# A change to a kernel

A Trainium2 kernel in raw Bass. Each change is traced through the code before it is run; then its result is given, and at the end why.

## The inputs

From the reference program:

~~~python
D_MODEL = 1024
BATCH = 1
SEQ = 1024
DEPTH = 1
CHUNK = 64
Q_BLOCK = 128
HEAD_DIM = D_MODEL // 16
NEG_INF = -1e30
H_A = 4
H_IDX = 4
D_IDX = HEAD_DIM // 2
TOPK_MAX = 256
H_B = 4
CONV_K = 4
H_C = 4
N_PREV_CHUNKS = 8
MAX_REL_PAST = 128
N_REL = CHUNK + MAX_REL_PAST
H_D = 4
DQ_D = HEAD_DIM // 2
W_A = H_A * HEAD_DIM
W_B = H_B * HEAD_DIM
W_C = H_C * HEAD_DIM
W_D = H_D * 2 * DQ_D
W_BRANCH = W_A
N_BRANCH = 4
COL_SIZES = (W_A, W_A, W_A, H_IDX * D_IDX, D_IDX, H_IDX,
             W_B, W_B, W_B, H_B, H_B, W_B,
             W_C, W_C, W_C,
             W_D, W_D, W_D)
C_IN = sum(COL_SIZES)
N_GROUPS = 4
EXPERTS_PER_GROUP = 8
N_EXPERTS = N_GROUPS * EXPERTS_PER_GROUP
TOP_K_INNER = 2
F_EXPERT = D_MODEL // 2
MOE_BLOCK = 128
kernel_name = 'hybrid_gated_dsa_mlstm_band_diffattn_hmoe'
_drawn_inputs = setup_inputs
def setup_inputs(seed: int = 0) -> dict:
    key = jax.random.key(seed)
    ks = jax.random.split(key, 24)
    f32 = jnp.float32
    nl = DEPTH
    def nrm(k, shape, scale):
        return jax.random.normal(k, shape, f32) * scale
    return {
        'x': nrm(ks[0], (BATCH, SEQ, D_MODEL), 1.0),
        'norm_mix_g': 1.0 + nrm(ks[1], (nl, D_MODEL), 0.01),
        'w_in': nrm(ks[2], (nl, D_MODEL, C_IN), D_MODEL ** -0.5),
        'conv_w': nrm(ks[3], (nl, CONV_K, 2 * W_B), CONV_K ** -0.5),
        'conv_b': nrm(ks[4], (nl, 2 * W_B), 0.01),
        'mlstm_i_bias': nrm(ks[5], (nl, H_B), 0.1),
        'mlstm_f_bias': jnp.linspace(3.0, 6.0, H_B, dtype=f32)[None, :] + nrm(ks[6], (nl, H_B), 0.1),
        'mlstm_norm_g': 1.0 + nrm(ks[7], (nl, W_B), 0.01),
        'relpos_bias': nrm(ks[8], (nl, H_C, N_REL), 0.1),
        'diff_lambda': nrm(ks[9], (nl, 4, DQ_D), 0.1),
        'diff_norm_g': 1.0 + nrm(ks[10], (nl, W_D), 0.01),
        'w_branch': nrm(ks[11], (nl, N_BRANCH, W_BRANCH, D_MODEL), W_BRANCH ** -0.5),
        'w_gate': nrm(ks[12], (nl, D_MODEL, N_BRANCH * D_MODEL), D_MODEL ** -0.5),
        'w_out': nrm(ks[13], (nl, D_MODEL, D_MODEL), (N_BRANCH * D_MODEL) ** -0.5),
        'norm_ffn_g': 1.0 + nrm(ks[14], (nl, D_MODEL), 0.01),
        'router_group_w': nrm(ks[15], (nl, D_MODEL, N_GROUPS), D_MODEL ** -0.5),
        'router_group_b': nrm(ks[16], (nl, N_GROUPS), 0.01),
        'router_expert_w': nrm(ks[17], (nl, D_MODEL, N_EXPERTS), D_MODEL ** -0.5),
        'router_expert_b': nrm(ks[18], (nl, N_EXPERTS), 0.01),
        'expert_w1': nrm(ks[19], (nl, N_EXPERTS, D_MODEL, F_EXPERT), D_MODEL ** -0.5),
        'expert_w3': nrm(ks[20], (nl, N_EXPERTS, D_MODEL, F_EXPERT), D_MODEL ** -0.5),
        'expert_w2': nrm(ks[21], (nl, N_EXPERTS, F_EXPERT, D_MODEL), F_EXPERT ** -0.5),
        'final_norm_g': 1.0 + nrm(ks[22], (D_MODEL,), 0.01),
    }
def setup_inputs(seed=0):
    import zlib
    import numpy as np
    out = dict(_drawn_inputs(seed))
    spreads = {}
    factors = {'norm_mix_g': 2.824,
     'conv_b': 27.349,
     'mlstm_i_bias': 64.0,
     'mlstm_norm_g': 45.869,
     'relpos_bias': 8.0,
     'diff_lambda': 4.0,
     'diff_norm_g': 27.688,
     'router_group_b': 31.801,
     'router_expert_b': 11.526,
     'final_norm_g': 31.862,
     'norm_ffn_g': 5.579}
    for name, (base, spread) in spreads.items():
        noise = np.random.default_rng([zlib.crc32(name.encode()), seed]).standard_normal(out[name].shape)
        drawn = base * np.exp(spread * noise) if base else spread * noise
        out[name] = jnp.asarray(drawn.astype(out[name].dtype))
    for name, factor in factors.items():
        out[name] = (out[name] * factor).astype(out[name].dtype)
    return out
~~~

## The kernel

This version passes the check below. Parts that the changes do not touch are left out, as marked.

~~~python
from contextlib import ExitStack
import concourse.bass as bass
from concourse import mybir
F32 = mybir.dt.float32
F32R = mybir.dt.float32r
I32 = mybir.dt.int32
U32 = mybir.dt.uint32
ALU = mybir.AluOpType
ACT = mybir.ActivationFunctionType
AX = mybir.AxisListType
P = 128
SEQ = 1024
DM = 1024
NT = SEQ // P
KC = DM // P
CH = 64
HD = 64
NH = 4
W = NH * HD
DI = 32
TOPK = 256
EPS = 1e-6
# ... lines 23 to 25 left out
BAND = 640
GW = W + 3 * NH
# ... lines 28 to 47 left out
def chained(eng, chain):
    sem, count = chain
    def link(ins):
        count[0] += 1
        ins.then_inc(sem, 1)
        eng.wait_ge(sem, count[0])
    return link
def build(nc, a):
    ctx = ExitStack()
    with ctx:
        first = 16512
        ctx.enter_context(nc.sbuf_tensor("sbuf_room", [P, 207 * 256], F32))
        def sb(name, shape, at_kb, dt=F32):
            return nc.alloc_sbuf_tensor_at(name, shape, dt, offset=first + int(at_kb * KB))
        early = []
        def sem(name):
            return nc.alloc_semaphore(name=name)
# ... lines 65 to 70 left out
        s.sb, s.sem, s.dram = sb, sem, dram
        s.dve_chain, s.act_chain, s.pool_chain = ((sem(n), [0]) for n in ("dve_chain", "act_chain", "pool_chain"))
        s.psum = ctx.enter_context(nc.psum_tensor("psum", [P, 8, 512], F32))
        s.ident = sb("ident", [P, P], 204)
        s.h_hi, s.h_lo = sb("h_hi", [P, KC, SEQ], 0, F32R), sb("h_lo", [P, KC, SEQ], 32, F32R)
# ... lines 76 to 78 left out
        s.oB = sb("oB", [P, NT, W], 112.25)
        s.g12 = sb("g12", [P, NT, 3 * NH], 122.25)
# ... lines 81 to 87 left out
        s.w_lo = [sb(f"w_lo{i}", [P, KC, P], 171.25 + 4 * i, F32R) for i in range(2)]
        s.w_hi = [sb(f"w_hi_{i}", [P, KC, P], 179.25 + 4 * i, F32R) for i in range(2)]
# ... lines 90 to 100 left out
        def split_high(act, i):
            act.wait_ge(s.w_in[i % 2], 16 * (i // 2 + 1))
            nc.scalar.activation(s.w_hi[i % 2][:, :, :], s.w[i % 2][:, :, :], ACT.Copy).then_inc(s.w_high_done, 1)
        def split_low(dve, i):
            dve.wait_ge(s.w_high_done, i + 1)
            nc.vector.tensor_tensor(s.w_lo[i % 2][:, :, :], s.w[i % 2][:, :, :], s.w_hi[i % 2][:, :, :].bitcast(F32),
                                    ALU.subtract).then_inc(s.w_low_done, 1)
        s.after_tile, s.load_w, s.split_high, s.split_low = after_tile, load_w, split_high, split_low
        half_steps = [(b, k) for b in range(2, NT) for k in range(2 * TOPK // 8)]
        taken = [0]
        def select(link, count):
            for b, k in half_steps[taken[0]:taken[0] + count]:
# ... lines 113 to 121 left out
        s.h2_rows = dram("h2_rows", [SEQ, DM])
# ... lines 123 to 126 left out
        s.ys = dram("ys", [SLOTS, DM])
        s.y_stored = [sem(f"y_stored{i}") for i in range(2)]
        s.x_in = [sem(f"x_in{i}") for i in range(NT)]
        s.squared = sem("squared")
        s.wb = [sb(f"wbr{i}", [P, 4, 2, P], 192 + 4 * i) for i in range(2)]
        s.sem = early_sem
        project(nc, a, s)
        attend(nc, a, s)
        s.sem = late_sem = sem
# ... lines 136 to 142 left out
        s.x2 = [sb(f"x2_{t}", [P, DM], 32 + 4 * t) for t in range(NT)]
# ... lines 144 to 149 left out
        s.wd = [[sb(f"wd{j}_{q}", [P, 2, DM], 128 + 16 * j + 8 * q) for q in range(2)] for j in range(2)]
# ... lines 151 to 159 left out
        s.sem = fresh_sem
        mix(nc, a, s)
        route(nc, a, s)
        s.sem = late_sem
# ... lines 164 to 166 left out
def project(nc, a, s):
    sb, sem, psum = s.sb, s.sem, s.psum
    xs = sb("xs", [P, NT, DM], 64)
    w12, w12_lo = sb("w12", [P, KC, GW], 139.25), sb("w12_lo", [P, KC, GW], 139.25, F32R)
    w12_hi = sb("w12_hi", [P, KC, GW], 147.75, F32R)
    wv, wv_lo = sb("wv", [P, KC, 512], 139.25), sb("wv_lo", [P, KC, 512], 139.25, F32R)
    wv_hi = sb("wv_hi", [P, KC, 512], 155.25, F32R)
    tile_buf = [sb(f"tile_buf{i}", [P, SEQ], 139.25 + 4 * i) for i in range(4)]
    v_buf = [sb(f"v_buf{i}", [P, 2 * W], 187.25 + 2 * i) for i in range(2)]
    idx_qk = sb("idx_qk", [P, 2, SEQ], 88.25)
# ... lines 177 to 183 stand in the diff
    conv = sb("conv", [P, 4, 5], 205.5)
    eps = sb("eps", [P, 1], 205.875)
    one = sb("one", [NH, 1], 205.9375)
    far = sb("far", [P, NH, 768], 122.75)
    rel = sb("rel", [P, NH, N_REL], 134.75)
    x_in = s.x_in
    small_in, rel_in, far_ready, far_out = sem("small_in"), sem("rel_in"), sem("far_ready"), sem("far_out")
    w12_in, w12_high, w12_low = sem("w12_in"), sem("w12_high"), sem("w12_low")
# ... lines 192 to 198 stand in the diff
    soft_ready, rows_done = sem("soft_ready"), sem("rows_done")
    idx_proj_taken = sem("idx_proj_taken")
    idx_ready, idx_taken, relu_used = sem("idx_ready"), sem("idx_taken"), sem("relu_used")
# ... lines 202 to 209 left out
    def tile_home(i):
        first = i - i % 2
        return kept[first][:, i % 2, :]
    def spill_place(i):
        kind, slot = (0, i - T_QC) if i < T_QA else (1, i - T_QA)
        return s.spill[kind, :, slot * SEQ:(slot + 1) * SEQ]
# ... lines 216 to 228 stand in the diff
            sp.dma_start(s.shifted, far[:, :, :]).then_inc(far_out, 16)
            sp.wait_ge(tok_ready, NT)
            sp.dma_start(wv[:, :, :], a["w_V"][0]).then_inc(wv_in, 16)
# ... lines 232 to 234 left out
            sp.wait_ge(tok_ready, 2 * NT)
# ... lines 236 to 239 left out
            for t in range(NT):
                sp.wait_ge(tok_taken, 2 * NT + t + 1)
                for kind in range(2):
                    at = 4 * SEQ + t * W
                    sp.dma_start(s.spill[1 - kind, :, at:at + W], v_buf[t % 2][:, kind * W:(kind + 1) * W]
# ... lines 245 to 251 left out
            for k in range(2):
                sp.wait_ge(v_stored[k], 32 * NT // 2)
            for k in range(4):
# ... lines 255 to 268 stand in the diff
            pool.tensor_copy(far[:, :, 0:511], rel[:, :, 0:1].to_broadcast([P, NH, 511]))
            pool.tensor_copy(far[:, :, 511:511 + N_REL], rel[:, :, :])
            pool.tensor_copy(far[:, :, 511 + N_REL:768],
                             rel[:, :, N_REL - 1:N_REL].to_broadcast([P, NH, 768 - 511 - N_REL])).then_inc(far_ready, 1)
            pool.wait_ge(xT_ready, 2 * KC)
            pool.memset(s.vB[:, :, :, HD:HD + 1], 1.0).then_inc(const_ready, 1)
# ... lines 275 to 310 stand in the diff
            link(nc.scalar.activation(rows[1][:, :], psum[0:NH, 6:8, :].rearrange("p a b -> p (a b)"),
                                      ACT.Identity, bias=ifb[:, 1:2]))
            link(nc.scalar.activation(rows[2][:, :], rows[1][:, :], ACT.Abs))
            link(nc.scalar.activation(rows[2][:, :], rows[2][:, :], ACT.Exp, scale=-1.0))
            nc.scalar.activation(rows[2][:, :], rows[2][:, :], ACT.Ln, bias=one[:, 0:1]).then_inc(soft_ready, 1)
            def v_high(c):
                act.wait_ge(wv_in, 16 * (c + 1))
                for q in range(4):
                    nc.scalar.activation(wv_hi[:, 2 * q:2 * q + 2, :], wv[:, 2 * q:2 * q + 2, :],
                                         ACT.Copy).then_inc(wv_high, 1)
            v_high(0)
            for n in range(4):
                s.after_tile(act, n // 2)
                nc.scalar.activation(idx_qk[:, n // 2, (n % 2) * 512:(n % 2 + 1) * 512], psum[:, n, :],
                                     ACT.Copy).then_inc(idx_proj_taken, 1)
            s.split_high(act, 2)
            n = 0
            for b in idx_blocks:
                for h in range(NH):
# ... lines 330 to 332 left out
                    k = 4 + 2 * (n % 2)
                    nc.scalar.activation(relu[n % 2][:, 0:width(b)],
                                         psum[:, k:k + 2, :].rearrange("p a b -> p (a b)")[:, 0:width(b)],
# ... lines 336 to 342 stand in the diff
                        nc.scalar.activation(s.vB[:, t, :, 0:HD],
                                             psum[:, t % 4, 0:W].rearrange("p (h d) -> p h d", d=HD), ACT.Copy)
                        nc.scalar.activation(s.v2[:, t, :], psum[:, t % 4, W:2 * W], ACT.Copy).then_inc(tok_taken, 1)
                    n += 1
            act.wait_ge(gate_cols, 1)
            nc.scalar.activation(s.a_tok[:, :, :], psum[:, 4, 0:NT * NH].rearrange("p (t h) -> p t h", h=NH),
                                 ACT.Copy).then_inc(gate_cols_taken, 1)
# ... lines 350 to 352 left out
            def tile_out(i):
                s.after_tile(act, i)
                bank = 4 + 2 * ((i + 1) % 2)
# ... lines 356 to 363 left out
                nc.scalar.activation(dst, psum[:, bank:bank + 2, :].rearrange("p a b -> p (a b)"),
                                     ACT.Copy).then_inc(proj_taken, 1)
                s.split_high(act, i + 2)
            def conv_sig(n):
                act.wait_ge(conv_ready, n + 1)
                nc.scalar.activation(relu[n % 2][:, :], conv_y[n % 2][:, :], ACT.Sigmoid).then_inc(sig_ready, 1)
            def v_out(t):
                act.wait_ge(tok_ready, 2 * NT + t + 1)
                if t >= 2:
                    act.wait_ge(v_stored[t % 2], 32 * (t // 2))
                nc.scalar.activation(v_buf[t % 2][:, :], psum[:, t % 4, :], ACT.Copy).then_inc(tok_taken, 1)
# ... lines 375 to 386 left out
        def _(dve):
# ... lines 388 to 399 left out
                ins.then_inc(conv_ready, 1)
            def silu(n):
                dve.wait_ge(sig_ready, n + 1)
# ... lines 403 to 431 stand in the diff
                for q in range(4):
                    dve.wait_ge(wv_high, 4 * c + q + 1)
                    nc.vector.tensor_tensor(wv_lo[:, 2 * q:2 * q + 2, :], wv[:, 2 * q:2 * q + 2, :],
                                            wv_hi[:, 2 * q:2 * q + 2, :].bitcast(F32), ALU.subtract).then_inc(wv_low, 1)
# ... lines 436 to 438 left out
            link(nc.vector.tensor_tensor(rows[1][:, :], rows[1][:, :], rows[2][:, :], ALU.subtract))
# ... lines 440 to 442 left out
            link(nc.vector.tensor_tensor(rows[0][:, :], rows[0][:, :], rows[2][:, :], ALU.subtract))
# ... lines 444 to 446 left out
            nc.vector.tensor_tensor(rows[1][:, :], s.negm[:, :], rows[2][:, :],
                                    ALU.subtract).then_inc(rows_done, 1)
# ... lines 449 to 451 left out
            for b in idx_blocks:
                wd = width(b)
                sc = s.sel[:, SEL_AT[b]:SEL_AT[b] + wd]
                for h in range(NH):
                    dve.wait_ge(idx_taken, n + 1)
                    wi = s.g12[:, b, h:h + 1]
                    if h == 0:
                        ins = nc.vector.tensor_scalar(sc, relu[n % 2][:, 0:wd], wi, None, ALU.mult)
                    else:
                        ins = nc.vector.scalar_tensor_tensor(out=sc, in0=relu[n % 2][:, 0:wd], scalar=wi, in1=sc,
# ... lines 462 to 480 left out
            for i in range(T_QC, NTT):
                s.split_low(dve, i + 2)
                s.select(link, 10)
# ... lines 484 to 514 stand in the diff
                    ins = nc.tensor.transpose(psum[0:NH, 4 + 2 * g + t // 4, (t % 4) * P:(t % 4 + 1) * P],
                                              s.g12[:, t, NH * (g + 1):NH * (g + 2)], s.ident[:, :])
                ins.then_inc(gate_rows, 1)
            def tile(i, bank):
                pe.wait_ge(s.w_low_done, i + 1)
                for h in range(2):
                    for k in range(KC):
                        for r, (w, x) in enumerate(((s.w_hi[i % 2], s.h_hi), (s.w_hi[i % 2], s.h_lo),
                                                    (s.w_lo[i % 2], s.h_hi))):
                            ins = nc.tensor.matmul(psum[:, bank + h, :], w[:, k, :], x[:, k, h * 512:(h + 1) * 512],
# ... lines 525 to 531 left out
            for b in idx_blocks:
                wd = width(b)
                for h in range(NH):
# ... lines 535 to 541 left out
                    ins.then_inc(idx_ready, 1)
                    if n == 0:
                        pe.wait_ge(wv_low, 4)
# ... lines 545 to 551 stand in the diff
            for g in range(2):
                for t in range(NT):
                    at = (g * NT + t) * NH
                    ins = nc.tensor.transpose(psum[:, 4, at:at + NH], rows[g][:, t * P:(t + 1) * P],
                                              s.ident[0:NH, 0:NH])
# ... lines 557 to 564 left out
                tile(i, 4 + 2 * ((i + 1) % 2))
            for i in range(T_QB, T_QC):
                proj(i)
# ... lines 568 to 574 stand in the diff
    sb, sem, psum = s.sb, s.sem, s.psum
    pbuf = [sb(f"pbuf{i}", [P, SEQ], 139.25 + 4 * i) for i in range(4)]
    pt = [sb(f"pt{i}", [P, 512], 155.25 + 2 * i) for i in range(4)]
    sq = sb("sq", [P, NT * NH, HD], 163.25)
    kt = sb("kt", [P, NT, W], 139.25)
# ... lines 580 to 586 left out
    bias = sb("bias", [P, NH, BAND], 112.25)
    mask01 = sb("mask01", [P, 3 * P], 202)
    zeros = sb("zeros", [CAP, DM], 191.25)
# ... lines 590 to 593 left out
    gainB = sb("gainB", [P, W], 197.25)
    gainD = sb("gainD", [P, W], 198.25)
# ... lines 596 to 601 left out
    eps = sb("eps2", [P, 1], 205.875)
# ... lines 603 to 666 left out
    with nc.Block() as block:
        @block.sync
        def _(sp):
            sp.dma_start(gainB[:, :], a["g_mlstm"].partition_broadcast(P)).then_inc(loads_in, 16)
            sp.dma_start(gainD[:, :], a["g_diff"].partition_broadcast(P)).then_inc(loads_in, 16)
            sp.dma_start(lam_in[:, :, :], a["lam"].partition_broadcast(P)).then_inc(loads_in, 16)
# ... lines 673 to 680 left out
            for k in range(2 * NGT):
# ... lines 682 to 687 left out
                if k == 2:
                    sp.wait_ge(zeros_ready, 1)
                    sp.dma_start(s.ys[NE * CAP:SLOTS, :].rearrange("(b p) n -> p b n", p=CAP),
                                 zeros[:, :].unsqueeze(1).to_broadcast([CAP, N_OV, DM])).then_inc(s.y_stored[1], 16)
# ... lines 692 to 717 left out
        def _(pool):
            link = chained(pool, s.pool_chain)
            pool.memset(eps[:, :], EPS).then_inc(aneg_ready, 1)
# ... lines 721 to 753 left out
            pool.tensor_tensor(yy, yy, s.oB[:, :, :].rearrange("p t (c n) -> p c t n", c=2), ALU.mult).then_inc(y_ready, 1)
# ... lines 755 to 757 left out
            pool.memset(bias[CH:P, :, 0:CH], NEG).then_inc(band_ready, 1)
# ... lines 759 to 763 left out
        def _(act):
            link = chained(act, s.act_chain)
            for n in range(NT // 2):
                act.wait_ge(prep_ready, n + 2)
                nc.scalar.activation(kt[:, 2 * n:2 * n + 2, :].rearrange("p t n -> p (t n)"),
                                     psum[:, KT_BANKS[n], :], ACT.Copy).then_inc(prep_taken, 1)
# ... lines 770 to 776 left out
            def root(n):
# ... lines 778 to 780 left out
                nc.scalar.activation(ms[kind][:, :], sq[:, :, 0:1].rearrange("p n o -> p (n o)"), ACT.Sqrt,
                                     bias=eps[:, 0:1], scale=1.0 / HD).then_inc(roots, 1)
            def gate_store(k):
# ... lines 784 to 786 left out
                nc.scalar.activation(gate_out[k % 2][:, :], psum[:, 7, :], ACT.Copy).then_inc(gate_taken, 1)
            at, m = 0, 0
            for u in range(NU + 1):
# ... lines 790 to 801 left out
                def diff_exp(r):
                    nc.scalar.activation(pbuf[bufs(u)[r]][:, 0:wd], slot_cols(r, wd), ACT.Exp,
                                         bias=stat[:, u % 4, 2 + r:3 + r], scale=DI ** -0.5,
                                         accum_out=sums[:, b % 2, h, r:r + 1]).then_inc(exp_done, 1)
                if kind == "D":
                    diff_exp(0)
                elif kind:
                    buf = pbuf[bufs(u)[0]][:, 0:wd]
                    nc.scalar.activation(buf, buf, ACT.Exp, bias=stat[:, u % 4, 0:1], scale=-1.0,
                                         accum_out=sums[:, b % 2, h, 0:1]).then_inc(exp_done, 1)
# ... lines 812 to 817 left out
                while u and at < len(groups) and (isinstance(groups[at][0], str) or groups[at][0] < u):
# ... lines 819 to 829 left out
                    nc.scalar.activation(dst, src, ACT.Copy).then_inc(pt_copied, 1)
# ... lines 831 to 839 left out
        def _(dve):
# ... lines 841 to 857 left out
            nc.vector.tensor_tensor(decay[:, 2, 1:NT, :], ends[:, 0, 1:NT, :], ends[:, 0, 0:NT - 1, :],
                                    ALU.subtract).then_inc(b_arg, 1)
# ... lines 860 to 930 left out
            for u in range(NU + 3):
# ... lines 932 to 981 left out
                if u == 3:
                    dve.wait_ge(roots, 1)
                    nc.vector.reciprocal(ms["B"][:, :], ms["B"][:, :]).then_inc(inverse, 1)
                if u == NB + 7:
                    dve.wait_ge(roots, 2)
                    nc.vector.reciprocal(ms["D"][:, :], ms["D"][:, :]).then_inc(inverse, 1)
# ... lines 988 to 1151 left out
def mix(nc, a, s):
    sb, sem, psum = s.sb, s.sem, s.psum
# ... lines 1154 to 1178 left out
    with nc.Block() as block:
# ... lines 1180 to 1200 left out
        def _(pe):
            for c, (d, m) in enumerate(steps):
# ... lines 1203 to 1209 left out
                for h in range(2):
                    cols = slice(h * 512, (h + 1) * 512)
# ... lines 1212 to 1217 left out
        def _(act):
            def high_b(d):
                if d >= 2:
                    act.wait_ge(wb_in[d % 2], 16 * (d // 2))
                nc.scalar.activation(wb_hi[d % 2][:, :, :, :], wb[d % 2][:, :, :, :], ACT.Copy).then_inc(wb_high, 1)
            def high_mix(d):
                act.wait_ge(mixed, d + 1)
                nc.scalar.activation(mix_hi[:, d, :], mixT[:, d, :], ACT.Copy).then_inc(mix_high, 1)
# ... lines 1226 to 1285 left out
def route(nc, a, s):
    sb, sem, psum = s.sb, s.sem, s.psum
    NBLK = NE + N_OV
    w_out, w_lo = s.w_out, sb("w_out_lo", [P, KC, DM], 64, F32R)
    w_hi = sb("w_out_hi", [P, KC, DM], 0, F32R)
# ... lines 1291 to 1293 left out
    gain = sb("gain2", [P, DM], 160)
# ... lines 1295 to 1298 left out
    ssq, rms = sb("ssq2", [P, NT], 201.5), sb("rms2", [P, NT], 201.5625)
    eps = sb("eps4", [P, 1], 201.625)
# ... lines 1301 to 1317 left out
    rw_in, gain_in = sem("rw_in"), sem("gain_in")
# ... lines 1319 to 1322 left out
    const_ready = sem("const_ready4")
    soft_in, soft_out, assigned, counted = sem("soft_in"), sem("soft_out"), sem("assigned"), sem("counted")
    hot_ready, hot_used = sem("hot_ready"), sem("hot_used")
    with nc.Block() as block:
        @block.sync
        def _(sp):
            for t in range(NT):
                sp.dma_start(s.x2[t][:, :], a["x"][t * P:(t + 1) * P, :]).then_inc(s.x_in[t], 16)
            sp.dma_start(gain[:, :], a["g_ffn"].partition_broadcast(P)).then_inc(gain_in, 16)
            sp.dma_start(rw[:, :, :], a["w_router"]).then_inc(rw_in, 16)
            sp.dma_start(rb[:, :], a["b_router"].partition_broadcast(P)).then_inc(rw_in, 16)
# ... lines 1334 to 1345 left out
        def _(pool):
            link = chained(pool, s.pool_chain)
            pool.memset(eps[:, :], EPS).then_inc(const_ready, 1)
            link(pool.memset(triu[:, :], 1.0))
            pool.affine_select(out=triu[:, :], in_=triu[:, :], compare_op=ALU.is_gt, fill=0.0, base=0,
                               pattern=[[1, P]], channel_multiplier=-1).then_inc(const_ready, 1)
            pool.memset(ones[:, :], 1.0).then_inc(const_ready, 1)
# ... lines 1353 to 1358 left out
            pool.iota(tok_id[:, :], pattern=[[P, NT]], base=0, channel_multiplier=1, **exact).then_inc(const_ready, 1)
        @block.scalar
        def _(act):
            for h, k in halves:
                act.wait_ge(s.w_out_in[h], 16)
                cols = slice(h * 512, (h + 1) * 512)
                nc.scalar.activation(w_hi[:, k:k + 2, cols], w_out[:, k:k + 2, cols], ACT.Copy).then_inc(w_high, 1)
            for t in range(NT):
                act.wait_ge(const_ready, 4)
                act.wait_ge(summed, t + 1)
                nc.scalar.activation(rms[:, t:t + 1], ssq[:, t:t + 1], ACT.Sqrt, bias=eps[:, 0:1],
                                     scale=1.0 / DM).then_inc(rooted, 1)
                for h in range(2):
# ... lines 1372 to 1374 left out
                    nc.scalar.activation(h2T[t % 2][:, 4 * h:4 * h + 4, :].rearrange("p c n -> p (c n)"),
                                         psum[:, 4 + h, :], ACT.Copy).then_inc(h2T_taken, 1)
# ... lines 1377 to 1381 left out
        def _(dve):
            link = chained(dve, s.dve_chain)
            for i, (h, k) in enumerate(halves):
                dve.wait_ge(w_high, i + 1)
                cols = slice(h * 512, (h + 1) * 512)
                nc.vector.tensor_tensor(w_lo[:, k:k + 2, cols], w_out[:, k:k + 2, cols],
                                        w_hi[:, k:k + 2, cols].bitcast(F32), ALU.subtract).then_inc(w_low, 1)
            dve.wait_ge(gain_in, 16)
            for t in range(NT):
                dve.wait_ge(out_ready, t + 1)
                dve.wait_ge(s.x_in[t], 32)
# ... lines 1393 to 1395 left out
                nc.vector.engine_nop().then_inc(x2_ready, 1)
# ... lines 1397 to 1425 left out
            nc.vector.tensor_tensor(g_d[:, :, :], lgg, spread(v[:, 0, :], NG), ALU.subtract).then_inc(soft_in, 1)
# ... lines 1427 to 1438 left out
            nc.vector.tensor_tensor(v[:, 5, :], v[:, 4, :], v[:, 3, :], ALU.subtract).then_inc(soft_in, 1)
# ... lines 1440 to 1444 left out
            nc.vector.engine_nop().then_inc(assigned, 1)
# ... lines 1446 to 1499 left out
        def _(pe):
            def project_out(t):
                if t >= 2:
                    pe.wait_ge(x2_ready, t - 1)
                for h in range(2):
                    for k in range(KC):
                        if t == 0 and k % 2 == 0:
                            pe.wait_ge(w_low, halves.index((h, k)) + 1)
                        toks, cols = slice(t * P, (t + 1) * P), slice(h * 512, (h + 1) * 512)
# ... lines 1509 to 1534 left out
            pe.wait_ge(const_ready, 4)
# ... lines 1536 to 1544 left out
def experts(nc, a, s):
    sb, sem, psum = s.sb, s.sem, s.psum
# ... lines 1547 to 1549 left out
    w_hi = [sb(f"w_hi{i}", [P, 2048], 160 + 8 * i, F32R) for i in range(4)]
# ... lines 1551 to 1560 left out
    xT_ready, xT_high, xT_low = sem("xT_ready5"), sem("xT_high"), sem("xT_low")
# ... lines 1562 to 1608 left out
    with nc.Block() as block:
# ... lines 1610 to 1636 left out
        def _(pool):
# ... lines 1638 to 1641 left out
            def body(i, j, start, last):
                if not isinstance(i, int) or i > 0:
                    pool.wait_ge(xT_ready, i * 2 + (j - 1))
# ... lines 1645 to 1661 left out
        def _(pe):
# ... lines 1663 to 1687 left out
            def body(i, j, start, last):
                if start:
                    pe.wait_ge(xg_in[0], 16)
                    x_transposes(0).then_inc(xT_ready, 1)
# ... lines 1692 to 1694 left out
                if not last:
                    pe.wait_ge(xg_in[1 - j], i * 16 + (16 + 16 * j))
                    x_transposes(1 - j).then_inc(xT_ready, 1)
# ... lines 1698 to 1727 left out
        def _(act):
            def high_a(i, j, q, used=None):
# ... lines 1730 to 1733 left out
                nc.scalar.activation(hi_a(j, q).rearrange("p c m n -> p (c m n)"),
                                     wa[j][q][:, :, :, :].rearrange("p c m n -> p (c m n)"),
                                     ACT.Copy).then_inc(a_high, 1)
            def high_b(i, j, q, used):
# ... lines 1738 to 1740 left out
                nc.scalar.activation(hi_b(j, q).rearrange("p f n -> p (f n)"),
                                     wb[j][q][:, :, :].rearrange("p f n -> p (f n)"), ACT.Copy).then_inc(b_high, 1)
            def x_high(i, j, first):
                act.wait_ge(xT_ready, i * 2 + (j + 1))
                if not first:
                    act.wait_ge(a_used, i * 8 + (4 * j - 4))
                nc.scalar.activation(x_flat(xT_hi[j]), x_banks(), ACT.Copy).then_inc(xT_high, 1)
            def y_out(i, j, first):
# ... lines 1749 to 1751 left out
                nc.scalar.activation(yo[j][:, :], y_banks().rearrange("p a b -> p (a b)"), ACT.Copy).then_inc(y_taken, 1)
                act.wait_ge(y_taken, i * 2 + (j + 1))
                act.dma_start(s.ys[bass.ds((i * 2 + j) * CAP, CAP), :], yo[j][:, :]).then_inc(y_stored[j], 16)
            def body(i, j, start, last):
# ... lines 1756 to 1767 left out
                nc.scalar.activation(act_[:, :], psum[0:CAP, UP, :], ACT.Sigmoid).then_inc(glu_ready, 1)
# ... lines 1769 to 1777 left out
                nc.scalar.activation(h_flat(hT_hi), h_bank(), ACT.Copy).then_inc(hT_high, 1)
# ... lines 1779 to 1787 left out
            def body(b):
                act.wait_ge(ov["xT"], b + 1)
                nc.scalar.activation(x_flat(xT_ov), x_banks(), ACT.Copy).then_inc(ov["xT_taken"], 1)
                act.wait_ge(ov["up"], b + 1)
                nc.scalar.activation(act_[:, :], psum[0:CAP, UP, :], ACT.Sigmoid).then_inc(ov["glu"], 1)
                act.wait_ge(ov["hT"], b + 1)
                nc.scalar.activation(h_flat(hT_ov), h_bank(), ACT.Copy).then_inc(ov["hT_taken"], 1)
                act.wait_ge(ov["y"], b + 1)
                nc.scalar.activation(yo[0][:, :], y_banks().rearrange("p a b -> p (a b)"),
                                     ACT.Copy).then_inc(ov["y_taken"], 1)
# ... lines 1798 to 1801 left out
        def _(dve):
# ... lines 1803 to 1806 left out
            def low_a(i, j, q):
                dve.wait_ge(a_high, i * 8 + (4 * j + q + 1))
                nc.vector.tensor_tensor(wa_lo[j][q][:, :, :, :].rearrange("p c m n -> p (c m n)"),
                                        wa[j][q][:, :, :, :].rearrange("p c m n -> p (c m n)"),
                                        hi_a(j, q).rearrange("p c m n -> p (c m n)").bitcast(F32),
                                        ALU.subtract).then_inc(a_low, 1)
            def low_b(i, j, q):
                dve.wait_ge(b_high, i * 4 + (2 * j + q + 1))
                nc.vector.tensor_tensor(wb_lo[j][q][:, :, :].rearrange("p f n -> p (f n)"),
                                        wb[j][q][:, :, :].rearrange("p f n -> p (f n)"),
                                        hi_b(j, q).rearrange("p f n -> p (f n)").bitcast(F32),
                                        ALU.subtract).then_inc(b_low, 1)
            def x_low(i, j):
                dve.wait_ge(xT_high, i * 2 + (j + 1))
                nc.vector.tensor_tensor(x_flat(xT_lo[j]), x_banks(), x_flat(xT_hi[j]).bitcast(F32),
                                        ALU.subtract).then_inc(xT_low, 1)
            def body(i, j, start, last):
# ... lines 1824 to 1839 left out
                nc.vector.tensor_tensor(h_flat(hT_lo), h_bank(), h_flat(hT_hi).bitcast(F32),
                                        ALU.subtract).then_inc(hT_low, 1)
# ... lines 1842 to 1851 left out
def combine(nc, a, s):
    sb, sem = s.sb, s.sem
# ... lines 1854 to 1857 left out
    ssq, rms, eps = sb("ssq6", [P, NT], 200), sb("rms6", [P, NT], 200.0625), sb("eps6", [P, 1], 200.125)
    fg_in, eps_set = sem("fg_in"), sem("eps_set")
    squared = s.squared
    y_in = [sem(f"y_in{t}") for t in range(NT)]
    stored = s.x_in
    summed, rooted, final = sem("summed6"), sem("rooted6"), sem("final")
    with nc.Block() as block:
        @block.sync
        def _(sp):
            sp.dma_start(fg[:, :], a["g_final"].partition_broadcast(P)).then_inc(fg_in, 16)
# ... lines 1868 to 1873 left out
        def _(pool):
            pool.memset(eps[:, :], EPS).then_inc(eps_set, 1)
# ... lines 1876 to 1882 left out
        def _(act):
            act.wait_ge(eps_set, 1)
            for t in range(NT):
# ... lines 1886 to 1888 left out
                nc.scalar.activation(junk[:, :], s.x2[t][:, :], ACT.Square,
                                     accum_out=ssq[:, t:t + 1]).then_inc(squared, 1)
                act.wait_ge(squared, NT + t + 1)
                nc.scalar.activation(rms[:, t:t + 1], ssq[:, t:t + 1], ACT.Sqrt, bias=eps[:, 0:1],
                                     scale=1.0 / DM).then_inc(rooted, 1)
        @block.vector
        def _(dve):
            link = chained(dve, s.dve_chain)
            dve.wait_ge(fg_in, 16)
            def finish(t):
                dve.wait_ge(rooted, t + 1)
                link(nc.vector.reciprocal(rms[:, t:t + 1], rms[:, t:t + 1]))
                nc.vector.scalar_tensor_tensor(out=ya[t][:, :], in0=s.x2[t][:, :], scalar=rms[:, t:t + 1], in1=fg[:, :],
                                               op0=ALU.mult, op1=ALU.mult).then_inc(final, 1)
            for t in range(NT):
# ... lines 1904 to 1909 left out
                nc.vector.engine_nop().then_inc(summed, 1)
# ... lines 1911 to 1913 left out
def laid_out(i):
    import numpy as np
    w = i["w_in"][0].reshape(KC, P, -1)
# ... lines 1917 to 1921 left out
        at += z
    def cat(*names):
        return np.concatenate([col[n] for n in names], axis=2).transpose(1, 0, 2)
# ... lines 1925 to 1931 stand in the diff
        "g_mlstm": i["mlstm_norm_g"][0],
        "g_diff": i["diff_norm_g"][0],
        "lam": i["diff_lambda"][0],
        "w_gate": i["w_gate"][0].reshape(KC, P, 4, KC, P).transpose(2, 3, 1, 0, 4),
        "w_branch": i["w_branch"][0].reshape(4, 2, P, KC, P).transpose(3, 2, 0, 1, 4),
# ... lines 1937 to 1939 left out
        .reshape(KC, P, NG + NE).transpose(1, 0, 2),
        "b_router": np.concatenate([i["router_group_b"][0], i["router_expert_b"][0]]),
        "expert_up": np.stack([i[n][0].reshape(NE, 4, 2, P, FE) for n in ("expert_w1", "expert_w3")],
                              axis=4).transpose(0, 1, 3, 2, 4, 5),
        "expert_down": i["expert_w2"][0].reshape(NE, 2, 2, P, DM).transpose(0, 1, 3, 2, 4),
        "g_final": i["final_norm_g"],
        "w_gates12": cat("ob", "wi", "ib", "fb"),
        "w_T": tiles.reshape(P, KC, NTT, P).transpose(2, 0, 1, 3),
# ... lines 1948 to 1950 left out
def kernel(**inputs):
# ... lines 1952 to 1959 left out
    aps["out"] = nc.dram_tensor("out", (SEQ, DM), F32, kind="ExternalOutput").ap()
    build(nc, aps)
    r = run_bass_kernel_spmd(nc, [arrays], core_ids=[0])
    return r.results[0]["out"].reshape(1, SEQ, DM)
~~~

## The check

Each version is built for the chip and then run in the instruction-level simulator with its race detector on. The run must end, and the outputs must be finite and agree with the reference within bounds. A version can fail by a data race, a semaphore race, a deadlock, NaN or inf, wrong values, a read of memory that it has not written, or a refusal by the build. The simulator fills memory that was never written with NaN and refuses most reads of bytes that still belong to an earlier tile. The race detector takes semaphore waits and drains, with what follows from them, as order. Queue order serves between TensorE's matmuls and transposes, except in the row-tile case below; on another engine it does not order a compute instruction's write after an earlier compute instruction's read, whatever the distance. It also counts as data races, when nothing orders them, two engines on one PSUM bank and 32-partition quadrant, reads included; two matmuls from different row tiles of one tiling mode into one bank and quadrant; and two Pool instructions in which different Q7 cores both read or both write the same 16 partitions, the cores being counted from each operand's start partition. A wait on an engine's compute instruction covers its earlier compute instructions. Most reads of SBUF or PSUM bytes last written under another tensor's name are refused, padding included.

## Change 1, to the kernel above

~~~diff
--- before.py
+++ after.py
@@ -177,7 +177,7 @@
     conv_y = [sb(f"conv_y{i}", [P, SEQ], 88.25 + 4 * i) for i in range(2)]
     relu = [sb(f"relu{i}", [P, SEQ], 96.25 + 4 * i) for i in range(2)]
     rows = [sb(f"rows{i}", [NH, SEQ], 64 + 4 * i) for i in range(4)]
-    gT = sb("gT", [P, KC], 205)
+    gain = sb("gain1", [P, DM], 187.25)
     rstd = sb("rstd", [P, NT], 205.125)
     ssq = sb("ssq", [P, NT], 205.25)
     ifb = sb("ifb", [NH, 2], 205.375)
@@ -192,7 +192,8 @@
     wv_in, wv_high, wv_low = sem("wv_in"), sem("wv_high"), sem("wv_low")
     ident_ready, const_ready = sem("ident_ready"), sem("const_ready")
     squared = s.squared
-    mean_ready, root_ready, normed = sem("mean_ready"), sem("root_ready"), sem("normed")
+    eps_ready, gain_in = sem("eps_ready"), sem("gain_in1")
+    root_ready, normed = sem("root_ready"), sem("normed")
     xT_ready, h_high, h_low = sem("xT_ready"), sem("h_high"), sem("h_low")
     tok_ready, tok_taken = sem("tok_ready"), sem("tok_taken")
     gate_rows = sem("gate_rows")
@@ -216,13 +217,15 @@
     with nc.Block() as block:
         @block.sync
         def _(sp):
-            sp.dma_start(gT[:, :], a["g_mix"]).then_inc(small_in, 16)
+            for t in range(NT):
+                sp.dma_start(xs[:, t, :], a["x"][t * P:(t + 1) * P, :]).then_inc(x_in[t], 16)
+                if t == 0:
+                    sp.dma_start(gain[:, :], a["g_mix"].partition_broadcast(P)).then_inc(gain_in, 16)
+                if t == 1:
+                    sp.dma_start(w12[:, :, :], a["w_gates12"]).then_inc(w12_in, 16)
             sp.dma_start(ifb[:, :], a["if_bias"]).then_inc(small_in, 16)
             sp.dma_start(conv[:, :, :], a["conv"]).then_inc(small_in, 16)
             sp.dma_start(rel[:, :, :], a["rel"].partition_broadcast(P)).then_inc(rel_in, 16)
-            for t in range(NT):
-                sp.dma_start(xs[:, t, :], a["x"][t * P:(t + 1) * P, :]).then_inc(x_in[t], 16)
-            sp.dma_start(w12[:, :, :], a["w_gates12"]).then_inc(w12_in, 16)
             for i in range(2):
                 s.load_w(sp, i)
             sp.wait_ge(far_ready, 1)
@@ -255,14 +258,14 @@
                 sp.wait_ge(tile_stored[k], 32)
         @block.gpsimd
         def _(pool):
+            pool.memset(eps[:, :], EPS).then_inc(eps_ready, 1)
             pool.memset(s.ident[:, :], 0.0).then_inc(ident_ready, 1)
             pool.wait_ge(ident_ready, 1)
             pool.affine_select(out=s.ident[:, :], in_=s.ident[:, :], compare_op=ALU.not_equal, fill=1.0,
                                base=0, pattern=[[-1, P]], channel_multiplier=1).then_inc(ident_ready, 1)
-            pool.memset(eps[:, :], EPS).then_inc(const_ready, 1)
             pool.memset(one[:, :], 1.0).then_inc(const_ready, 1)
             pool.memset(s.sel4[:, :, :], 0.0).then_inc(const_ready, 1)
-            pool.wait_ge(const_ready, 3)
+            pool.wait_ge(const_ready, 2)
             pool.affine_select(out=s.sel4[:, :, :], in_=s.sel4[:, :, :], compare_op=ALU.not_equal, fill=1.0,
                                base=0, pattern=[[-1, NH], [0, P]], channel_multiplier=1).then_inc(const_ready, 1)
             pool.wait_ge(rel_in, 16)
@@ -275,36 +278,42 @@
         @block.scalar
         def _(act):
             link = chained(act, s.act_chain)
-            for t in range(NT):
-                act.wait_ge(x_in[t], 16)
-                nc.scalar.activation(relu[t % 2][:, :], xs[:, t, :], ACT.Square,
-                                     accum_out=ssq[:, t:t + 1]).then_inc(squared, 1)
-                if t < NT - 1:
+            def h_out(t):
+                for q in range(2):
+                    act.wait_ge(xT_ready, 2 * t + q + 1)
+                    nc.scalar.activation(s.h_hi[:, 4 * q:4 * q + 4, t * P:(t + 1) * P],
+                                         psum[:, (2 * t + q) % 4, :].rearrange("p (c n) -> p c n", n=P),
+                                         ACT.Copy).then_inc(h_high, 1)
+            def tok_out(t):
+                act.wait_ge(tok_ready, t + 1)
+                nc.scalar.activation(s.g12[:, t, :], psum[:, 4 + t % 4, W:GW], ACT.Copy)
+                nc.scalar.activation(s.oB[:, t, :], psum[:, 4 + t % 4, 0:W], ACT.Copy).then_inc(tok_taken, 1)
+            act.wait_ge(eps_ready, 1)
+            for t in range(NT + 4):
+                if t < NT:
+                    act.wait_ge(x_in[t], 16)
+                    nc.scalar.activation(relu[t % 2][:, :], xs[:, t, :], ACT.Square,
+                                         accum_out=ssq[:, t:t + 1]).then_inc(squared, 1)
                     act.wait_ge(squared, t + 1)
-            act.wait_ge(mean_ready, 1)
-            act.wait_ge(const_ready, 4)
-            nc.scalar.activation(rstd[:, :], ssq[:, :], ACT.Sqrt, bias=eps[:, 0:1],
-                                 scale=1.0 / DM).then_inc(root_ready, 1)
-            act.wait_ge(small_in, 48)
-            def h_out(n):
-                h, c = n // KC, n % KC
-                act.wait_ge(xT_ready, n + 1)
-                nc.scalar.activation(s.h_hi[:, c, h * 512:(h + 1) * 512], psum[:, n % 4, :], ACT.Copy,
-                                     scale=gT[:, c:c + 1]).then_inc(h_high, 1)
-            for n in range(KC):
-                h_out(n)
-            act.wait_ge(w12_in, 16)
-            for q in range(2):
-                nc.scalar.activation(w12_hi[:, 4 * q:4 * q + 4, :], w12[:, 4 * q:4 * q + 4, :],
-                                     ACT.Copy).then_inc(w12_high, 1)
-            for n in range(KC, 2 * KC):
-                h_out(n)
-            s.split_high(act, 0)
-            s.split_high(act, 1)
-            for t in range(NT):
-                act.wait_ge(tok_ready, t + 1)
-                nc.scalar.activation(s.g12[:, t, :], psum[:, t % 4, W:GW], ACT.Copy)
-                nc.scalar.activation(s.oB[:, t, :], psum[:, t % 4, 0:W], ACT.Sigmoid).then_inc(tok_taken, 1)
+                    nc.scalar.activation(rstd[:, t:t + 1], ssq[:, t:t + 1], ACT.Sqrt, bias=eps[:, 0:1],
+                                         scale=1.0 / DM).then_inc(root_ready, 1)
+                if t == 1:
+                    act.wait_ge(w12_in, 16)
+                    for q in range(2):
+                        nc.scalar.activation(w12_hi[:, 4 * q:4 * q + 4, :], w12[:, 4 * q:4 * q + 4, :],
+                                             ACT.Copy).then_inc(w12_high, 1)
+                if 2 <= t < NT + 2:
+                    h_out(t - 2)
+                if t == NT:
+                    s.split_high(act, 0)
+                if t == NT + 1:
+                    s.split_high(act, 1)
+                if t >= 4:
+                    tok_out(t - 4)
+            act.wait_ge(const_ready, 3)
+            act.wait_ge(small_in, 32)
+            act.wait_ge(tok_taken, NT)
+            nc.scalar.activation(s.oB[:, :, :], s.oB[:, :, :], ACT.Sigmoid)
             act.wait_ge(gate_rows, 2)
             link(nc.scalar.activation(rows[0][:, :], psum[0:NH, 4:6, :].rearrange("p a b -> p (a b)"),
                                       ACT.Identity, bias=ifb[:, 0:1]))
@@ -336,7 +345,7 @@
                                          ACT.Relu).then_inc(idx_taken, 1)
                     if n == 2:
                         s.split_high(act, 3)
-                        act.wait_ge(const_ready, 5)
+                        act.wait_ge(const_ready, 4)
                     if n % 3 == 2:
                         t = n // 3
                         act.wait_ge(tok_ready, NT + t + 1)
@@ -403,29 +412,30 @@
                 nc.vector.tensor_tensor(tile_home(T_QB + n), conv_y[n % 2][:, :], relu[n % 2][:, :],
                                         ALU.mult).then_inc(conv_done, 1)
                 dve.wait_ge(conv_done, n + 1)
-            dve.wait_ge(squared, NT)
-            nc.vector.engine_nop().then_inc(mean_ready, 1)
-            dve.wait_ge(root_ready, 1)
-            link(nc.vector.reciprocal(rstd[:, :], rstd[:, :]))
-            for t in range(NT):
-                nc.vector.tensor_scalar(xs[:, t, :], xs[:, t, :], rstd[:, t:t + 1], None,
-                                        ALU.mult).then_inc(normed, 1)
-            def h_rest(n):
-                h, c = n // KC, n % KC
-                dve.wait_ge(h_high, n + 1)
-                cols = slice(h * 512, (h + 1) * 512)
-                nc.vector.scalar_tensor_tensor(out=s.h_lo[:, c, cols], in0=psum[:, n % 4, :], scalar=gT[:, c:c + 1],
-                                               in1=s.h_hi[:, c, cols].bitcast(F32), op0=ALU.mult, op1=ALU.subtract
-                                               ).then_inc(h_low, 1)
-            dve.wait_ge(small_in, 48)
-            for n in range(KC):
-                h_rest(n)
-            for q in range(2):
-                dve.wait_ge(w12_high, q + 1)
-                nc.vector.tensor_tensor(w12_lo[:, 4 * q:4 * q + 4, :], w12[:, 4 * q:4 * q + 4, :],
-                                        w12_hi[:, 4 * q:4 * q + 4, :].bitcast(F32), ALU.subtract).then_inc(w12_low, 1)
-            for n in range(KC, 2 * KC):
-                h_rest(n)
+            def h_rest(t):
+                for q in range(2):
+                    dve.wait_ge(h_high, 2 * t + q + 1)
+                    toks = slice(t * P, (t + 1) * P)
+                    nc.vector.tensor_tensor(s.h_lo[:, 4 * q:4 * q + 4, toks],
+                                            psum[:, (2 * t + q) % 4, :].rearrange("p (c n) -> p c n", n=P),
+                                            s.h_hi[:, 4 * q:4 * q + 4, toks].bitcast(F32),
+                                            ALU.subtract).then_inc(h_low, 1)
+            dve.wait_ge(gain_in, 16)
+            for t in range(NT + 2):
+                if t < NT:
+                    dve.wait_ge(root_ready, t + 1)
+                    link(nc.vector.reciprocal(rstd[:, t:t + 1], rstd[:, t:t + 1]))
+                    nc.vector.scalar_tensor_tensor(out=xs[:, t, :], in0=xs[:, t, :], scalar=rstd[:, t:t + 1],
+                                                   in1=gain[:, :], op0=ALU.mult, op1=ALU.mult).then_inc(normed, 1)
+                if t == 1:
+                    for q in range(2):
+                        dve.wait_ge(w12_high, q + 1)
+                        nc.vector.tensor_tensor(w12_lo[:, 4 * q:4 * q + 4, :], w12[:, 4 * q:4 * q + 4, :],
+                                                w12_hi[:, 4 * q:4 * q + 4, :].bitcast(F32),
+                                                ALU.subtract).then_inc(w12_low, 1)
+                if t >= 2:
+                    h_rest(t - 2)
+            dve.wait_ge(small_in, 32)
             s.split_low(dve, 0)
             s.split_low(dve, 1)
             def v_low(c):
@@ -484,31 +494,35 @@
         @block.tensor
         def _(pe):
             pe.wait_ge(ident_ready, 2)
-            for n in range(2 * KC):
-                h, c = n // KC, n % KC
-                pe.wait_ge(normed, 4 * (h + 1))
-                if n >= 4:
-                    pe.wait_ge(h_low, n - 3)
-                for t in range(4):
-                    ins = nc.tensor.transpose(psum[:, n % 4, t * P:(t + 1) * P],
-                                              xs[:, 4 * h + t, c * P:(c + 1) * P], s.ident[:, :])
-                ins.then_inc(xT_ready, 1)
-            def tok_part(n, cols, w_hi, w_lo, first, count):
+            def tok_part(n, bank, cols, w_hi, w_lo, first, count):
                 t = n % NT
                 for i in range(first, first + count):
                     k, r = i // 3, i % 3
                     x, w = ((s.h_hi, w_hi), (s.h_hi, w_lo), (s.h_lo, w_hi))[r]
-                    ins = nc.tensor.matmul(psum[:, n % 4, 0:cols], x[:, k, t * P:(t + 1) * P], w[:, k, 0:cols],
+                    ins = nc.tensor.matmul(psum[:, bank, 0:cols], x[:, k, t * P:(t + 1) * P], w[:, k, 0:cols],
                                            start=(i == 0), stop=(i == 3 * KC - 1))
                 if first + count == 3 * KC:
                     ins.then_inc(tok_ready, 1)
-            pe.wait_ge(w12_low, 2)
+            def turn(t):
+                pe.wait_ge(normed, t + 1)
+                for q in range(2):
+                    n = 2 * t + q
+                    if n >= 4:
+                        pe.wait_ge(h_low, n - 3)
+                    for c in range(4):
+                        ins = nc.tensor.transpose(psum[:, n % 4, c * P:(c + 1) * P],
+                                                  xs[:, t, (4 * q + c) * P:(4 * q + c + 1) * P], s.ident[:, :])
+                    ins.then_inc(xT_ready, 1)
+            turn(0)
             for t in range(NT):
+                if t + 1 < NT:
+                    turn(t + 1)
                 if t == 0:
-                    pe.wait_ge(h_low, 2 * KC)
+                    pe.wait_ge(w12_low, 2)
+                pe.wait_ge(h_low, 2 * t + 2)
                 if t >= 4:
                     pe.wait_ge(tok_taken, t - 3)
-                tok_part(t, GW, w12_hi, w12_lo, 0, 3 * KC)
+                tok_part(t, 4 + t % 4, GW, w12_hi, w12_lo, 0, 3 * KC)
             pe.wait_ge(tok_taken, NT)
             for g in range(2):
                 for t in range(NT):
@@ -545,7 +559,7 @@
                     t = n // 3
                     if n % 3 == 0 and t >= 4:
                         pe.wait_ge(tok_taken, NT + t - 3)
-                    tok_part(NT + t, 512, wv_hi, wv_lo, 8 * (n % 3), 8)
+                    tok_part(NT + t, t % 4, 512, wv_hi, wv_lo, 8 * (n % 3), 8)
                     n += 1
             pe.wait_ge(rows_done, 1)
             pe.wait_ge(idx_taken, 23)
@@ -568,7 +582,7 @@
             pe.wait_ge(wv_low, 8)
             for t in range(NT):
                 pe.wait_ge(tok_taken, 2 * NT + t - 3)
-                tok_part(2 * NT + t, 512, wv_hi, wv_lo, 0, 3 * KC)
+                tok_part(2 * NT + t, t % 4, 512, wv_hi, wv_lo, 0, 3 * KC)
             for i in range(T_QC, NTT):
                 proj(i)
 def attend(nc, a, s):
@@ -1925,7 +1939,7 @@
     tiles = cat("qi", "ki", "ki", "ki", "ki", "qb", "kb", "qc", "kc", "qa", "ka", "qd", "kd")
     out = {
         "x": i["x"][0],
-        "g_mix": i["norm_mix_g"][0].reshape(KC, P).T,
+        "g_mix": i["norm_mix_g"][0],
         "if_bias": np.stack([i["mlstm_i_bias"][0], i["mlstm_f_bias"][0]], axis=1),
         "conv": np.concatenate([i["conv_w"][0], i["conv_b"]], axis=0).reshape(5, 4, P).transpose(2, 1, 0),
         "rel": i["relpos_bias"][0][:, ::-1],
~~~

### Trace

1. The hunks, in order.
 - Buffers: `gT` goes; `gain` "gain1" [P, DM] arrives at 187.25.
 - Semaphores: `mean_ready` goes; `eps_ready` and `gain_in` arrive.
 - SP: x tiles come first, with gain and w12 interleaved; `small_in` now gets two DMAs.
 - Pool: eps moves to its own semaphore; `const_ready` counts drop by one.
 - ACT: a pipelined loop of NT+4 trips (square, root, w12 split, `h_out`, `split_high`, `tok_out`), then one Sigmoid over oB; the later wait goes 5 to 4.
 - DVE: a loop of NT+2 trips with gain applied in xs, and `h_rest` per token tile.
 - PE: `turn(t)` uses banks 0-3, first-phase `tok_part` uses banks 4-7; later calls pass `t % 4`.
 - Host: `g_mix` becomes flat.

2. Does gain collide? DM*4 = 4 KiB, so 187.25 to 191.25. `w_hi_1` is 183.25 to 187.25, ending exactly there. `v_buf` shares 187.25 to 191.25, and its first write is `v_out(0)`, behind `tok_ready` 17. That count needs `tile` and V matmuls on h, which need `normed`, incremented by the last reader of gain. The placement of `s.w` and `s.sel` is left out; both are in use while `v_buf` is live, so printed lifetimes speak against overlap. The DMA writes gain under its own name and DVE waits `gain_in` 16, the full count.

3. Small loads: ifb and conv give 32, and both waits say 32, so all data has landed. No wait stands before any of these SP DMAs, so x, gain, w12 and the first two `load_w` issue freely as far as printed.

4. Pool counts: one gives 1, the sel4 memset 2, `pool.wait_ge(const_ready, 2)` needs both, the select gives 3, and the vB memset gives 4 after `xT_ready` 2*KC = 16. `turn` increments twice for 8 tiles, which is 16. ACT waits 3 for `one`, and 4 before writing vB columns. Eps is covered by `eps_ready` 1 before the first root. Could the vB memset overwrite xs while it is read? Count 16 puts all transposes behind it, and each transpose follows `normed`, which follows root and square.

5. ACT by hand. t=0: `x_in[0]`, Square to relu[0] and ssq[0], wait squared 1, Sqrt to rstd[0], `root_ready` 1. Column t is private. Trip t=2 reuses relu[0], and the wait on squared already ordered trip 0. Total squared is 8, which fits `NT + t + 1` in `combine`.

6. DVE by hand. t=0: root 1, linked reciprocal on column 0, then the in-place product in xs with gain, normed 1. The scalar read is fenced by `link`, as the Trainium skill's Vector engine page demands for a same-engine read after write. t=1: the same, then `w12_high` 1 and 2; ACT issues those in its own t=1 after `root_ready` 2, so no cycle. t=2: root 3, normed 3, `h_rest(0)` on `h_high` 1 and 2. t=8, 9: `h_rest(6)` and `h_rest(7)`, reaching `h_low` 16.

7. Can PE, ACT and DVE block each other? PE: turn(0) with normed 1; turn(1) with normed 2; `w12_low` 2; `h_low` 2; tok 0. ACT t=2 emits `root_ready` 3 before waiting on turn(0), so DVE t=2 proceeds and gives `h_low` 2. Middle: tok 4 waits `h_low` 10 and `tok_taken` 1. `h_low` 10 is `h_rest(4)` at DVE t=6, needing `h_out(4)` at ACT t=6, needing turn(4), which PE issued before tok 3. Before it, ACT t=5 runs tok_out(1), needing only tok 1. Last: turn(7) needs `h_low` 12, DVE t=7, needing `h_out(5)` at ACT t=7 and turn(5), issued before tok 4. ACT t=8 needs turn(6) and tok 4; ACT t=9 needs turn(7), issued before tok 6; ACT t=11 needs tok 7, whose `tok_taken` 4 is tok_out(3) at ACT t=7. Every dependency points backward.

8. PSUM banks 0-3: transpose group n writes bank n%4. For n=4, `h_low` 1 means DVE finished group 0, and DVE had waited for ACT's `h_high` 1, so neither engine still reads the bank. ACT and DVE on one bank are sequenced by `h_high`. Banks 4-7: tok 4 returns to bank 4 on `tok_taken` 1, whose increment sits on the second of two ACT reads and covers the first. Accumulation groups own a bank each, so no `first_mm` clears another's bits, as the PSUM page of the Trainium skill warns.

9. What follows on the banks? Gate-row transposes use banks 4-7 after `tok_taken` 8. The idx tiles are read from banks 0-3; their matmuls come after PE's own wait for `h_low` 16, which closes the last DVE and ACT reads there. V tokens use t%4, the same value n%4 gave for n = 8+t and 16+t.

10. Indices: xs columns (4q+c)*128 turn into bank columns c*128, and `h_out` puts them at h_hi[:, 4q+c, t*128 onward]. `h_rest` subtracts from the same places. Both gain and rstd multiply before the transpose; algebra is unchanged. `h_rest` has one PSUM input, which is legal; the Copy on 4x128 views reads and writes equal shapes.

11. oB: Copy per tile, then `act.wait_ge(tok_taken, NT)` before the in-place Sigmoid, so the same-engine hazard is fenced. The Sigmoid has no increment. Its printed reader is Pool in `attend`, after later ACT increments and the block end; PE reads only g12, fenced by `tok_taken`.

12. w12: `w12_lo` aliases w12; DVE waits `w12_high` per half before overwriting that half, and PE waits `w12_low` 2. The wv DMA follows `tok_ready` 8, so readers of w12_hi and w12_lo are done.

13. Weighing: no printed line yields a fault. The riskiest new access is the transpose into bank n%4 while ACT and DVE drain it, closed by `pe.wait_ge(h_low, n - 3)`. What remains is left-out waits on `const_ready` or `small_in`, and the unseen placements. The forecast is a pass.

Verdict before the run: it passes the check (chance of passing: 85 in 100).

### Result

The version passed the check. It also gave the right result on a Trainium2 chip.

## Why change 1 passed

A near version deadlocked:

~~~text
DeadlockException: Deadlock detected!
simulate(): machine quiescent with 49 timeline(s) still parked — deadlock:
  core 0 I-127: parked on SemWait { wait: SyncWait { sync_type: semaphore, id: 139, ant_name: Some("tok_ready"), wait_mode: sem_ge_imm, wait_value: Some(8), wait_reg: None }, receive_overhead_ns: 0 }
  core 0 I-1448: parked on SemWait { wait: SyncWait { sync_type: semaphore, id: 140, ant_name: Some("tok_taken"), wait_mode: sem_ge_imm, wait_value: Some(1), wait_reg: None }, receive_overhead_ns: 29 }
~~~

From that version to this one:

~~~diff
--- before.py
+++ after.py
@@ -285,6 +285,10 @@
                                          psum[:, (2 * t + q) % 4, :].rearrange("p (c n) -> p c n", n=P),
                                          ACT.Copy).then_inc(h_high, 1)
+            def tok_out(t):
+                act.wait_ge(tok_ready, t + 1)
+                nc.scalar.activation(s.g12[:, t, :], psum[:, 4 + t % 4, W:GW], ACT.Copy)
+                nc.scalar.activation(s.oB[:, t, :], psum[:, 4 + t % 4, 0:W], ACT.Copy).then_inc(tok_taken, 1)
             act.wait_ge(eps_ready, 1)
-            for t in range(NT + 2):
+            for t in range(NT + 4):
                 if t < NT:
                     act.wait_ge(x_in[t], 16)
@@ -299,14 +303,16 @@
                         nc.scalar.activation(w12_hi[:, 4 * q:4 * q + 4, :], w12[:, 4 * q:4 * q + 4, :],
                                              ACT.Copy).then_inc(w12_high, 1)
-                if t >= 2:
+                if 2 <= t < NT + 2:
                     h_out(t - 2)
+                if t == NT:
+                    s.split_high(act, 0)
+                if t == NT + 1:
+                    s.split_high(act, 1)
+                if t >= 4:
+                    tok_out(t - 4)
             act.wait_ge(const_ready, 3)
             act.wait_ge(small_in, 32)
-            s.split_high(act, 0)
-            s.split_high(act, 1)
-            for t in range(NT):
-                act.wait_ge(tok_ready, t + 1)
-                nc.scalar.activation(s.g12[:, t, :], psum[:, 4 + t % 4, W:GW], ACT.Copy)
-                nc.scalar.activation(s.oB[:, t, :], psum[:, 4 + t % 4, 0:W], ACT.Sigmoid).then_inc(tok_taken, 1)
+            act.wait_ge(tok_taken, NT)
+            nc.scalar.activation(s.oB[:, :, :], s.oB[:, :, :], ACT.Sigmoid)
             act.wait_ge(gate_rows, 2)
             link(nc.scalar.activation(rows[0][:, :], psum[0:NH, 4:6, :].rearrange("p a b -> p (a b)"),
~~~

The place likeliest to break is bank reuse by the token matmuls. PE runs `turn(t + 1)`, then `pe.wait_ge(tok_taken, t - 3)`, then tile t, so token tile 4 waits for `tok_taken` 1 before PE can issue `turn(6)`.

In the near version ACT's program put every `h_out` through `h_out(7)` before its first `tok_taken` increment. `h_out(6)` waits for `xT_ready` 13, which `turn(6)` supplies. PE sat before token tile 4 with that turn still behind it in its program, and ACT never reached the increment. The message shows this: one parked wait is `tok_taken` at 1, and `tok_ready` at 8, which SP's wv load needs, never comes. The message prints only these two waits; that ACT stood at `h_out(6)` follows from the code, since PE's `h_low` 10 was already met and `turn(5)` was already issued.

Here `if t >= 4:` with `tok_out(t - 4)` puts `tok_out(0)` in ACT's trip 4, after `h_out(2)` and before `h_out(6)` in trip 8. It needs only token tile 0, which PE issues before tile 4. Trip 7 gives `tok_taken` 4 for tile 7. The deciding rule is in the code: each engine takes its waits in program order, so ACT must release a bank before waiting on work that PE issues behind it. The message confirms the `tok_taken` half of it.

The trace in hindsight. The forecast was right. Step 7 decided it: token tile 4 "waits `h_low` 10 and `tok_taken` 1", with `tok_out` spread through ACT's trips, so every dependency points backward. Recounts agree: `h_low` 10 is `h_rest(4)`, `turn(7)` needs `h_low` 12, tile 7 needs `tok_taken` 4. Step 13 named the transposes into banks 0-3 as riskiest, while the near run broke on the order in step 7. Steps 2 and 4 rest partly on left-out placements of `s.w`, `s.sel` and `vB`; step 3 on the unprinted `load_w`; step 9 on unprinted tile lines. The simulator and chip passes leave none of these as a failure in the runs made.

To carry over. When a change interleaves two PSUM pipelines on one engine pair, check that the draining engine releases each bank earlier in its program than any wait on work the producer issues after its own wait for that release.
